# A change to a kernel

A Trainium2 kernel in raw Bass. Each change is traced through the code before it is run; then its result is given, and at the end why.

## The inputs

From the reference program:

~~~python
D_MODEL = 1024
BATCH = 1
SEQ = 512
DEPTH = 1
DEC_BATCH = 8
DEC_SEQ = 4
PAST_LEN = 4096
PAGE_SIZE = 128
N_MEM = 256
EPS = 1e-6
ML_HEADS = 4
ML_DH = D_MODEL // 8
ML_W = ML_HEADS * ML_DH
ML_CONV = 4
ML_CHUNK = 64
RW_DH = 64
RW_HEADS = (D_MODEL // 2) // RW_DH
RW_W = RW_HEADS * RW_DH
RW_LORA_W = 64
RW_LORA_A = 64
RW_LORA_G = 128
RW_IN = 3 * RW_W + RW_LORA_W + RW_LORA_A + RW_LORA_G
RW_GN_EPS = 64e-5
XA_HEADS = 4
XA_DH = D_MODEL // 8
XA_W = XA_HEADS * XA_DH
N_BRANCH = 3
BR_W = D_MODEL // 2
IN_W = 2 * ML_W + ML_W + ML_W + 2 * ML_HEADS + RW_IN + XA_W + N_BRANCH * D_MODEL
PK_HEADS = 8
PK_NKEYS = 128
PK_N_EXP = PK_NKEYS * PK_NKEYS
PK_DKEY = 256
PK_TOPK = 16
PK_BLOCK = 128
kernel_name = 'hybrid_mlstm_rwkv7_memattn_peer_step'
~~~

The reference program's inputs, by name, type and shape:

~~~text
x_prompt: float32 [1, 512, 1024]
x_sample: float32 [8, 4, 1024]
state_mlstm_C: float32 [1, 8, 4, 128, 128]
state_mlstm_n: float32 [1, 8, 4, 128]
state_mlstm_m: float32 [1, 8, 4]
state_mlstm_conv: float32 [1, 8, 3, 1024]
state_rwkv_S: float32 [1, 8, 8, 64, 64]
state_rwkv_shift: float32 [1, 8, 1792]
cache_mem_k: float32 [1, 8, 256, 4, 128]
cache_mem_v: float32 [1, 8, 256, 4, 128]
mem_prompt: float32 [1, 256, 1024]
norm_mix: float32 [1, 1024]
w_in: float32 [1, 1024, 7432]
ml_conv_w: float32 [1, 4, 1024]
ml_conv_b: float32 [1, 1024]
ml_gate_b: float32 [1, 8]
ml_norm_w: float32 [1, 512]
rw_mu: float32 [1, 1792]
rw_w0: float32 [1, 512]
rw_w2: float32 [1, 64, 512]
rw_a0: float32 [1, 512]
rw_a2: float32 [1, 64, 512]
rw_g2: float32 [1, 128, 512]
rw_kk: float32 [1, 512]
rw_ka: float32 [1, 512]
rw_rk: float32 [1, 8, 64]
rw_ln_w: float32 [1, 512]
rw_ln_b: float32 [1, 512]
mem_norm: float32 [1, 1024]
w_mk: float32 [1, 1024, 512]
w_mv: float32 [1, 1024, 512]
w_branch: float32 [1, 3, 512, 1024]
w_out: float32 [1, 1024, 1024]
norm_ffn: float32 [1, 1024]
pk_wq: float32 [1, 1024, 2048]
pk_k1: float32 [1, 128, 128]
pk_k2: float32 [1, 128, 128]
pk_u: float32 [1, 16384, 1024]
pk_v: float32 [1, 16384, 1024]
norm_final: float32 [1024]
~~~

## The kernel

This version passes the check below. Parts that the changes do not touch are left out, as marked.

~~~python
from contextlib import ExitStack
import concourse.bass as bass
from concourse import mybir
F32 = mybir.dt.float32
F32R = mybir.dt.float32r
U32 = mybir.dt.uint32
I32 = mybir.dt.int32
ALU = mybir.AluOpType
ACT = mybir.ActivationFunctionType
AX_X = mybir.AxisListType.X
P = 128
D = 1024
DT = D // P
TP = 512
NB, NS = 8, 4
TS = NB * NS
T = TP + TS
NTT = TP // P + 1
MH = 4
RH, RD = 8, 64
RP = RH // 2
CH = 64
NC = TP // CH
NMEM = 256
NRW = 14
PH, PK, NK = 8, 16, 128
# ... lines 27 to 37 left out
NSLOT = 4
# ... lines 39 to 47 left out
NCAND = sum(n * w for _, n, w in RUNS)
NGT = 128
ND = T - NGT
EB = 32
NEB = ND // EB
EQT = 4
NQT = NK // EQT
NOH = 4
NRING = 3
# ... lines 57 to 63 stand in the diff
FIN = {0: 5, 1: 5, 2: 7, 3: 8, 4: 9, 5: 10, 6: 6, 7: 6}
ACC_FROM = 16
HALF = T // 2
NCBLK = 2088
AREN = 28400
AREN2 = 19200
def product_order():
    o = ["ms0", "gi", "gf"] + [f"qk{n}" for n in range(8)] + [f"v{t}" for t in range(NTT)] + ["gt"]
# ... lines 72 to 82 left out
    inv = lambda i, j: [f"i{2 * i}_{j}", f"i{2 * i + 1}_{j}"]
# ... lines 84 to 86 left out
    for i in range(NC // 2):
        c, d, more = 2 * i, 2 * i + 1, i + 1 < NC // 2
# ... lines 89 to 103 left out
    for n in range(DT):
        for j in range(3):
            o += [f"gb{n}_{j}", f"gg{n}_{j}"]
# ... lines 107 to 111 left out
ORDER = product_order()
NO = {k: i for i, k in enumerate(ORDER)}
# ... lines 114 to 128 left out
def weight_stream():
# ... lines 130 to 137 left out
    for n in range(DT):
        for j in range(3):
            s += [(f"gb{n}_{j}", "w_branch", 4 * j, 4, n * P, P, f"gb{n}_{j}")]
            s += [(f"gg{n}_{j}", "w_in", 0, DT, OFF_GATE + j * D + n * P, P, f"gg{n}_{j}")]
    s += [(f"x{n}", "w_out", 0, DT, n * P, P, f"x{n}") for n in range(DT)]
    s += [(f"pq{i}", "wq", 0, DT, i * P, P, f"pq{i}") for i in range(16)]
    return s
WS = weight_stream()
# ... lines 146 to 154 stand in the diff
    return hots_slot(u) + 2
# ... lines 156 to 162 stand in the diff
def dot_slot(j):
    return min(s for s in range(NK) if dotted_by(s + 1) > j)
def gathered_by(e):
    return min(P, max(0, (e - ACC_FROM) * P // (NK - 2 - ACC_FROM)))
def bc(ap, axis, n):
    a = ap.unsqueeze(axis)
    shape = list(a.shape)
    shape[axis] = n
# ... lines 171 to 174 left out
    def __call__(self, ins, sem=None):
# ... lines 176 to 180 left out
def hybrid_layer(nc, a, o):
    ctx = ExitStack()
    with ctx:
        def sb(name, shape, dt=F32, stack=ctx):
            return stack.enter_context(nc.sbuf_tensor(name, shape, dt))
        sems = {}
        def S(name):
            if name not in sems:
                sems[name] = ctx.enter_context(nc.semaphore(name))
            return sems[name]
# ... lines 191 to 197 left out
        early = ExitStack()
        CBLK = sb("CBLK", [P, NCBLK], stack=early)
        HT = sb("HT", [P, DT, T], stack=early)
        W = sb("W", [P, NW, DT, P], stack=early)
        BR = sb("BR", [P, 12, T], stack=early)
        part = ExitStack()
        arena = sb("arena", [P, AREN], stack=part)
        part.close()
        SGB = sb("SGB", [P, 3, T], stack=part)
        TMP = sb("TMP", [P, 2, T], stack=part)
        YM = sb("YM", [P, 2, T], stack=part)
        DH, DL, YH, YL = [sb(n, [P, DT, T], F32R, part) for n in ("DH", "DL", "YH", "YL")]
        GWH, GWL = [sb(n, [P, 2, DT, P], F32R, part) for n in ("GWH", "GWL")]
        part.close()
        early.close()
        AX = sb("AX", [P, NAX, ND])
        IT = sb("IT", [P, 3, ND])
        WGT, GATG, ACTG = [sb(n, [P, P]) for n in ("WGT", "GATG", "ACTG")]
        EIDX = sb("EIDX", [P, 2, P], U32)
        GU = [sb(f"GU{i}", [P, D]) for i in range(NGU - 1)]
        spare = NCBLK + DT * T - NAX * ND - 3 * ND - 5 * P - (NGU - 1) * D
# ... lines 219 to 221 left out
        XH, XL = [sb(n, [P, DT, ND], F32R, part) for n in ("XH", "XL")]
        OH = sb("OH", [P, NOH, 2, 4, P], stack=part)
        part.close()
        sb("XHL", [P, 2 * DT * ND], stack=part)
        TQ = sb("TQ", [P, 4, D], stack=part)
        part.close()
        GROW = sb("GROW", [P, NGR, D], stack=part)
        ACC = sb("ACC", [P, 2, D], stack=part)
        part.close()
        YO = sb("YO", [P, DT, T], stack=part)
        part.close()
        sb("XHLOH", [P, 2 * DT * ND + NOH * 8 * P])
        RAW = sb("RAW", [P, NRING, DT * P])
        XTOK = sb("XTOK", [P, D])
        GU.append(sb(f"GU{NGU - 1}", [P, D]))
        arena2 = sb("arena2", [P, AREN2], stack=part)
        part.close()
        GST = sb("GST", [P, 2, P, EB])
        GQ = sb("GQ", [P, 2, NEB, EQT, EB])
        AIN = sb("AIN", [P, NAX, ND])
        WH, WL = [sb(n, [P, NRING, ND], F32R) for n in ("WH", "WL")]
        PS = ctx.enter_context(nc.psum_tensor("PS", [P, NSLOT, 2, 512], F32))
        def carve(at, *shapes, arena=arena):
            out = []
            for shape in shapes:
# ... lines 247 to 249 left out
                v = arena[:, at:at + n]
# ... lines 251 to 256 left out
            return out + [at]
        (blk, tri, rmask, low16, up16, upoff, id2, smask, slow, srm, bmask, bexp, reset, sel, used) = carve(
            0, (P,), (P,), (2, CH), (CH,), (CH,), (CH,), (CH,), (TS,), (TS,), (2, TS), (NB, TS), (NB,), (T,), (MH, P),
            arena=CBLK)
        assert used == NCBLK
        smask, slow, srm, bexp, sel = smask[0:TS], slow[0:TS], srm[0:2 * TS], bexp[0:2 * TS], sel[0:MH]
        low = 26336
        top = arena[:, low + D:low + 2 * D]
# ... lines 265 to 273 stand in the diff
                    (NTT, 3, MH), (8, 27), (8, 24), (NTT,), (NTT,), (NTT,), (NTT,), (TS,), (2,), (NB,), (1 + NB,), (NB,))
        CV = DD.rearrange("p a b -> p (a b)")[:, 0:2 * T].rearrange("p (a b) -> p a b", a=2)
        rows = BR[0:MH, 4:12]
        IR, FR, LR, FC, GR, MR, MT, EM = [rows[:, i, :] for i in range(8)]
        ONR, WG = EM, LR
        RW, AR, BK, ARS, BKS, G2, S0, ST, WE, WES, LO, SH, bt = carve(
            0, (NRW, T), (RP, NC, 2, CH), (RP, NC, 2, CH), (RP, 2, TS), (RP, 2, TS), (512,), (RP, NB, RD),
            (2, RP, RD), (RP, NC), (RP, NB), (NRW, 9), (NRW, NB))
        RPD, TW, LW, AG, KN, SQB, CC, EW, EN, EP, KPB, OMK, WA, _ = carve(
            bt, (2, 1 + TP + NB * 5), (T,), (T,), (T,), (T,), (T,), (T,), (T,), (T,), (T,), (T,), (RP,),
            (512,))
        ZB, AKM, RM, _ = carve(bt, (2, 9, RP, CH), (4, RP, CH), (4, 2, RP, CH))
        TR, U0S, US, INV, _ = carve(0, (2, 3, RP, CH), (RP, RD), (RP, RD), (4, RP, CH),
                                    arena=BR[:, 4:12].rearrange("p a b -> p (a b)"))
        ABS, QSS, MS, XS, AM, UVS, BKTS, UVE, _ = carve(
            bt, (RH, 2 * TS), (RH, TS), (RH, TS), (RH, TS), (2, RP, NB, TS), (RH, RD), (RP, P), (2, NB, RD))
        YC, YQ, _ = carve(bt, (T,), (T,))
        (MEM, MN, MKT, MV, PA, PAT, KB, VBM, XM, PM, PT3, c1, c2, c3, _) = carve(
# ... lines 292 to 294 left out
        (QT, SC, SC2, _) = carve(0, (3, T), (4, NTT, P), (4, NTT, P), arena=arena2)
        (V16, IX, IF, CAND, CAND2, EQ, TOP, PX, P8, P5, P3, P1, ROW0, ROWB, AFX, BFX, KSEL, GAT, e1, at2) = carve(
            2 * P * EB, (NPT, 16, PK), (NPT, 16, PK), (NPT, 16, PK), (PH, NCAND), (PH, NCAND), (2, P, PK), (PH, PK),
            (PH, PK), (P,), (P,), (P,), (P,), (P,), (P,), (2, P), (2, P), (2, P), (2, PH, PK), (PH,), arena=arena2)
# ... lines 299 to 302 left out
        gate_table = nc.dram_tensor("gate_table", [NQT, P, NEB * EQT * EB], F32, kind="Internal").ap()
        mm = S("mm")
# ... lines 305 to 307 left out
        def slot(key):
            return PS[:, SLOT[key]]
        def take(eng, key):
            eng.wait_ge(mm, NO[key] + 1)
# ... lines 312 to 325 left out
        def slot_free(eng, i):
            eng.wait_ge(ev[i], MADE[i])
# ... lines 328 to 334 left out
        def _(sp):
# ... lines 336 to 339 left out
            for i, (_, name, k0, nk, c0, wd, _) in enumerate(WS):
                if i >= NW:
                    sp.wait_ge(mm, NO[WS[i - NW][6]] + 1)
                src = a[name][k0 * P:(k0 + nk) * P, c0:c0 + wd].rearrange("(k p) n -> p k n", p=P)
                sp.dma_start(W[:, i % NW, 0:nk, 0:wd], src).then_inc(wl[i % NW], 16)
            sp.wait_ge(bar, 16)
            def load_raw(s):
                if s >= NRING:
                    sp.wait_ge(S("lo"), s - NRING + 1)
                src = a["uT"][:, s].rearrange("p k n -> p (k n)") if s < NK else a["vT"][:, s - NK]
# ... lines 350 to 352 left out
                sp.dma_start(gate_table[:, :, k * EQT * EB:(k + 1) * EQT * EB].rearrange("g p n -> p g n"),
                             GST[:, k % 2].rearrange("p (g e) t -> p g (e t)", e=EQT)).then_inc(S(f"gw{k % 2}"), 16)
            def load_act(e):
                sp.wait_ge(S(f"st{e % NAX}"), 16 * (e // NAX + 1))
                if e >= NAX:
                    sp.wait_ge(S("wlo"), e - NAX + 1)
                sp.dma_start(AIN[:, e % NAX], table_a[e]).then_inc(S(f"ain{e % NAX}"), 16)
            def load_gates(q):
# ... lines 361 to 367 stand in the diff
                if s in stores:
                    store_gates(stores[s])
            for i in range(2):
                sp.wait_ge(S(f"gw{i}"), 16 * ((NEB + 1 - i) // 2))
            for e in range(3):
                load_raw(NK + e)
                load_act(e)
# ... lines 375 to 387 left out
        def _(pool):
            step = Steps(pool, S("pl"))
            def fill(tile, value):
                step(pool.memset(tile, value))
            def turn_tiles(phase):
                first, n, depth = TILES[phase]
                for i in range(first, first + n + depth):
# ... lines 395 to 407 stand in the diff
                step(pool.affine_select(out=tile, in_=tile, compare_op=ALU.is_ge, fill=0.0, base=base,
                                        pattern=pattern, channel_multiplier=row))
            fill(ones[:], 1.0)
            pool.sem_inc(S("const"), 1)
            fill(ident[:], 0.0)
            step(pool.affine_select(out=ident[:], in_=ident[:], compare_op=ALU.not_equal, fill=1.0, base=0,
                                    pattern=[[-1, P]], channel_multiplier=1))
# ... lines 415 to 474 left out
            turn_tiles("M")
# ... lines 476 to 485 left out
                fill(RPD[:, i, 0:1], 0.0)
            fill(ST, 0.0)
            pool.sem_inc(S("const"), 1)
            for dst, src, n in ((SH, "shT", "in0"), (WA, "wa", "in1"), (G2, "g2", "in2"), (S0, "s0T", "in3")):
                pool.dma_start(dst, a[src]).then_inc(S(n), 16)
            turn_tiles("R")
            pool.wait_ge(S("rwin"), 2 * NRW)
# ... lines 493 to 498 stand in the diff
            barrier(pool, 2)
            pool.dma_start(MEM, a["memT"].rearrange("(k p) t -> p k t", p=P)).then_inc(S("in0"), 16)
            for r in range(2):
                if r:
                    turn_tiles("A")
                for h in (2 * r, 2 * r + 1):
                    if r:
                        pool.wait_ge(mm, NO[f"ds{h - 2}"] + 1)
                    pool.dma_start(KB[:, h % 2], a["memkT"][:, h]).then_inc(S(f"ldk{h % 2}"), 16)
                for h in (2 * r, 2 * r + 1):
                    if r:
                        pool.wait_ge(mm, NO[f"do{h - 2}"] + 1)
# ... lines 511 to 516 left out
            turn_tiles("G")
            barrier(pool, 4)
            pool.dma_start(KSEL, a["keysT"]).then_inc(S("in1"), 16)
            turn_tiles("Q")
# ... lines 521 to 542 left out
        def _(act):
# ... lines 544 to 593 left out
            for t in range(NTT):
                _, m = tcols(t)
# ... lines 596 to 654 left out
            def inverse_copy(c, i):
                key = f"i{c}_{i}"
# ... lines 657 to 679 left out
            for i in range(NC // 2):
                c, d, more = 2 * i, 2 * i + 1, i + 1 < NC // 2
# ... lines 682 to 712 left out
            for h in range(MH):
# ... lines 714 to 716 left out
                if h:
                    act.wait_ge(mm, NO[f"ao{h - 1}"] + 1)
# ... lines 719 to 728 left out
            def weight_high(i):
                w = WNO[SPLIT[i]]
                act.wait_ge(wl[w % NW], 16 * (w // NW + 1))
                if i >= 2:
                    act.wait_ge(mm, NO[SPLIT[i - 2]] + 1)
# ... lines 734 to 756 left out
            for i in range(2 * PH + 1):
                if i < 2 * PH:
# ... lines 759 to 765 left out
                if i:
# ... lines 767 to 772 left out
                    if full_tiles + 1 < NPT:
                        m = PTILES[NPT - 1][1]
                        f(SC[0:m, q % 4, NPT - 1, :], ps[0:m, 1, P:2 * P], ACT.Copy)
# ... lines 776 to 779 left out
            def high(s):
# ... lines 781 to 783 left out
                elif s == 0:
                    act.wait_ge(mm, NO["pq15"] + 1)
# ... lines 786 to 791 left out
            def gelu(e):
# ... lines 793 to 795 left out
                nc.scalar.activation(AX[:, e % NAX], PS[:, e % NRING, 0, 0:ND], ACT.Gelu).then_inc(S("af"), 1)
# ... lines 797 to 807 left out
            def gated_hots(u):
                act.wait_ge(S("oheq"), u + 1)
                for x in range(4):
                    hot = OH[:, u % NOH, 1, x]
                    ins = nc.scalar.activation(hot, hot, ACT.Copy, scale=IT[:, 2, 4 * u + x:4 * u + x + 1])
                ins.then_inc(S("oh1"), 1)
            def copy_unit(u):
                k = u // 8
                if u % 8 == 0 and k >= 2:
                    act.wait_ge(S(f"gw{k % 2}"), 16 * (k // 2))
                act.wait_ge(S("ohf"), u + 1)
                nc.scalar.activation(GST[:, k % 2, :, (u % 8) * 4:(u % 8 + 1) * 4].rearrange("p n t -> p t n"),
                                     PS[:, 3, u % 2].rearrange("p (t n) -> p t n", t=4), ACT.Copy).then_inc(S("ge"), 1)
            high(0)
            high(1)
            for s in range(2 * NK):
                if s + 2 < 2 * NK:
                    high(s + 2)
                    if s + 2 >= NK:
                        weighted_high(s + 2 - NK)
                if 1 <= s <= NK:
                    gelu(s - 1)
                if 2 <= s <= NK:
                    store_act(s - 2)
                if s == NK:
                    store_act(NK - 1)
# ... lines 834 to 843 stand in the diff
            act.wait_ge(S("fin"), 1)
            table_for_root(ones[:, 0:1])
            for i, k in enumerate((0, 1, 6, 7, 2, 3, 4, 5)):
                act.wait_ge(S("fin"), FIN[k])
                nc.scalar.activation(YO[:, k, :], XT[:, k, :], ACT.Square).then_inc(S("sqk"), 1)
            root(3, T)
        @block.tensor
        def _(pe):
# ... lines 852 to 860 left out
            def mul(out, lhsT, rhs, first=True, last=True):
                return nc.tensor.matmul(out, lhsT, rhs, start=first, stop=last)
            def turn(out, in_):
                n = in_.shape[0]
                return nc.tensor.transpose(out, in_, ident[0:n, 0:n])
# ... lines 866 to 869 left out
            def both(ps, lhs, src, nk, m=P, cols=((0, HALF), (HALF, HALF)), ready=None):
                for part, (c0, n) in enumerate(cols):
                    for k in range(nk):
                        if ready is not None and part == 0:
                            pe.wait_ge(S("hn"), ready + k + 1)
                        ins = mul(ps[0:m, part, 0:n], lhs(k), src(k)[:, c0:c0 + n], k == 0, k == nk - 1)
# ... lines 876 to 880 left out
            def exact(out, w, x, first, last):
                (wh, wlo), (xh, xlo) = w, x
                for c in range(2):
                    mul(out[:, c, 0:HALF], wh, xh[:, c * HALF:(c + 1) * HALF], first, False)
# ... lines 885 to 907 left out
            for t in range(NTT):
                c0, m = tcols(t)
                ps = room(f"v{t}")
                for c in range(4):
                    w = weights(f"v{c}")
                    for k in range(DT):
                        ins = mul(ps[0:m, 0, c * P:(c + 1) * P], HT[:, k, c0:c0 + m], w[:, k, :], k == 0, k == DT - 1)
# ... lines 915 to 918 left out
            for t in range(NTT):
                c0, m = tcols(t)
                for i, r in enumerate((GR, EM, WG)):
                    ins = turn(ps[0:m, 0, (t * 3 + i) * MH:(t * 3 + i + 1) * MH], r[:, c0:c0 + m])
            ins.then_inc(mm, 1)
            def keys_turned(h):
# ... lines 925 to 929 left out
                for t in range(NTT):
                    c0, m = tcols(t)
                    ins = turn(ps[0:m, t // 4, (t % 4) * P:(t % 4 + 1) * P], QK[:, MH + h, c0:c0 + m])
                ins.then_inc(mm, 1)
            def scores(h, i):
                qh, kh = QK[:, h, :], QK[:, MH + h, :]
                ps = room(f"s{h}_{i}")
# ... lines 937 to 944 left out
            for h in range(MH):
# ... lines 946 to 974 left out
                for t in range(NTT):
                    c0, m = tcols(t)
                    ins = turn(ps[:, t // 4, (t % 4) * P:(t % 4) * P + m], HH[0:m, t, :])
# ... lines 978 to 1022 left out
            def inverse(c, i):
# ... lines 1024 to 1033 left out
                ps = room(f"i{c}_{i}")
# ... lines 1035 to 1094 left out
            for i in range(NC // 2):
                c, d, more = 2 * i, 2 * i + 1, i + 1 < NC // 2
# ... lines 1097 to 1116 left out
            pe.wait_ge(S("stnew"), NC)
# ... lines 1118 to 1143 left out
            for p in range(RP):
                ins = turn(ps[0:2 * TS, 0, p * P:(p + 1) * P], BKS[:, p].rearrange("p a b -> p (a b)"))
# ... lines 1146 to 1220 left out
            for h in range(MH):
# ... lines 1222 to 1225 left out
                for s in range(2):
                    for t in range(4):
                        ins = turn(ps[:, s, t * P:(t + 1) * P], PA[:, h % 2, t, s * P:(s + 1) * P])
# ... lines 1229 to 1244 left out
            for s in range(2):
                ins = turn(ps[:, 0, s * P:(s + 1) * P], PA[:, 0, 0, s * P:(s + 1) * P])
# ... lines 1247 to 1264 left out
            for n in range(DT):
                for j in range(3):
                    project(f"gb{n}_{j}", lambda k: BR[:, 4 * j + k, :], 4)
                    if n + j == 0:
                        pe.wait_ge(S("dlo"), 1)
                    project_split(f"gg{n}_{j}", DH, DL)
# ... lines 1271 to 1282 left out
            for i in range(2 * PH + 1):
                if i < 2 * PH:
                    project(f"pq{i}", ht, ready=None if i else 2 * DT)
                if i == 0:
                    ps = room("xt")
                    for k in range(DT):
                        ins = turn(ps[:, k // 4, (k % 4) * P:(k % 4 + 1) * P], HT[:, k, ND:T])
                    ins.then_inc(mm, 1)
                if i:
                    pe.wait_ge(S("pqe"), i)
                    ps = room(f"ps{i - 1}")
                    for t, (c0, m) in enumerate(PTILES):
                        r, at = score_at(t)
                        ins = mul(ps[0:m, r, at:at + P], QT[:, (i - 1) % 3, c0:c0 + m], KSEL[:, (i - 1) % 2, :])
                    ins.then_inc(mm, 1)
            def first_products(s):
# ... lines 1299 to 1301 left out
                else:
                    slot_free(pe, s)
                ps = PS[:, s % NRING, 0, 0:ND]
# ... lines 1305 to 1310 left out
            def second_products(e):
# ... lines 1312 to 1314 left out
                for d in (6, 7, 4, 5, 0, 1, 2, 3):
                    if e == 0 and d < 6 and d % 2 == 0:
                        pe.wait_ge(S("af"), NK - 2 + {4: 0, 0: 1, 2: 2}[d])
                    ps = PS[:, d // 2, d % 2, 0:ND]
                    vh, vl = [x[:, s % NRING, d * P:(d + 1) * P] for x in (HI, LO_)]
                    mul(ps, vh, WH[:, e % NRING], e == 0, False)
                    mul(ps, vh, WL[:, e % NRING], False, False)
                    ins = mul(ps, vl, WH[:, e % NRING], False, e == NK - 1)
                ins.then_inc(S("pu"), 1)
# ... lines 1324 to 1336 stand in the diff
                    ins = mul(PS[:, 3, u % 2, x * P:(x + 1) * P], OH[:, u % NOH, 0, x], OH[:, u % NOH, 1, x])
                ins.then_inc(S("ohf"), 1)
            pe.wait_ge(S("xsplit"), 1)
# ... lines 1340 to 1346 stand in the diff
            pe.wait_ge(S("ge"), 8 * NEB)
            for e in range(NK):
                second_products(e)
            pe.wait_ge(S("fin"), 2)
            pe.wait_ge(S("accsum"), 1)
            for k in range(DT):
                ins = turn(PS[:, 0, k // 4, (k % 4) * NGT:(k % 4 + 1) * NGT], ACC[0:NGT, 0, k * P:(k + 1) * P])
                if k % 4 == 3:
                    ins.then_inc(S("accT"), 1)
            pe.wait_ge(S("fin"), 4)
            for i, k in enumerate((0, 1, 6, 7, 2, 3, 4, 5)):
                pe.wait_ge(S("sqk"), i + 1)
                for c in range(2):
                    ins = mul(PS[:, 3, c, 0:HALF], ones[:], YO[:, k, c * HALF:(c + 1) * HALF], i == 0, i == DT - 1)
            ins.then_inc(S("ms3"), 1)
        @block.vector
        def _(dve):
# ... lines 1364 to 1375 left out
            def copy(out, x, sem=None):
                step(dve.tensor_copy(out, x), sem)
# ... lines 1378 to 1381 left out
            def turn_tile(phase):
                i, (first, n, depth) = turned_tiles[0], TILES[phase]
                assert first <= i < first + n
                turned_tiles[0] += 1
                dve.wait_ge(S(f"tin{i % 2}"), 16 * (i // 2 + 1))
                k = i - depth
                if k >= first:
                    dve.wait_ge(S(f"tout{k % 2}"), 64 * (k // 2 + 1))
                x, y = tile_in[phase][(i - first) % depth], tile_out[phase][(i - first) % depth]
                dve.transpose(y.rearrange("p (b k r) -> p b k r", b=4, k=DT), x.rearrange("p (k b r) -> p b k r", k=DT, b=4)
                              ).then_inc(S("tr"), 1)
            def norm(i, src, dst, g, n):
                if n == T:
                    full(f"ms{i}", lambda x: dve.tensor_scalar(halves(rstd), x, 1.0 / D, EPS, ALU.mult, ALU.add))
                else:
                    ps = take(dve, f"ms{i}")
                    give(dve, dve.tensor_scalar(rstd[:, 0:n], ps[:, 0, 0:n], 1.0 / D, EPS, ALU.mult, ALU.add), f"ms{i}")
# ... lines 1399 to 1417 left out
            copy(fs[:, :, 0], lf[:, :, 0])
# ... lines 1419 to 1429 left out
            copy(MO[0:MH, 0:1], MT[:, TP - 1:TP])
            copy(MO[0:MH, 1:1 + NB], MT[:, TP:T].rearrange("p (b t) -> p b t", b=NB)[:, :, NS - 1], S("gates"))
            tt(EI[0:MH].rearrange("p (b t) -> p b t", b=NB), bc(M0[0:MH], 2, NS), ms_, ALU.subtract, S("gi"))
            for n in range(8):
# ... lines 1434 to 1436 left out
                q = QKP[:, n, 3 + TP:].rearrange("p (b t) -> p b t", b=NB)
                cp = CV[:, n % 2, 0:TP]
                cs = CV[:, n % 2, TP:T].rearrange("p (b t) -> p b t", b=NB)
                ts(cp, QKP[:, n, 0:TP], v("conv_w", n), ALU.mult, v("conv_b", n), ALU.add)
                ts(cs, q[:, :, 0:4], v("conv_w", n), ALU.mult, v("conv_b", n), ALU.add)
                for j in range(1, 4):
                    stt(cp, QKP[:, n, j:j + TP], v("conv_w", 8 * j + n), cp, ALU.mult, ALU.add)
# ... lines 1444 to 1450 stand in the diff
            give(dve, dve.tensor_copy(GTM[0:TS, 4], ps[0:TS, 0, 4 * 3 * MH:5 * 3 * MH].rearrange("p (b c) -> p b c", b=3)),
                 "gt")
            def exponents(h):
                dve.wait_ge(S("mbr"), h + 1)
                mb = MB[:, h % 2]
                for i in range(4):
                    ts(DD[:, i, i * P:TP], mb[:, i * P:TP], GTM[:, i, 0, h:h + 1], ALU.subtract, 0.0, ALU.max, S("dd"))
# ... lines 1458 to 1465 left out
            def weigh(h, i):
                dve.wait_ge(S("ddx"), 5 * h + i + 1)
                ps = take(dve, f"s{h}_{i}")
# ... lines 1469 to 1472 left out
                give(dve, dve.scalar_tensor_tensor(out=DD[:, i, i * P:TP], in0=ps[:, 0, 0:TP - i * P], scalar=SCALE,
                                                   in1=DD[:, i, i * P:TP], op0=ALU.mult, op1=ALU.mult), f"s{h}_{i}")
                dve.tensor_tensor(DD[:, i, i * P:(i + 1) * P], DD[:, i, i * P:(i + 1) * P], tri[:], ALU.mult)
            def turned(h):
                dve.wait_ge(S("so"), h + 1)
                ps = take(dve, f"t{h}")
                for part, (c0, n) in enumerate(COLS):
                    c = slice(c0, c0 + n)
                    ins = dve.scalar_tensor_tensor(out=BR[:, h, c], in0=ps[:, part, 0:n], scalar=v("ml_norm", h),
# ... lines 1482 to 1484 left out
            for h in range(MH):
# ... lines 1486 to 1511 left out
                tt(HH, NU[:, :, 0:P], bc(s1, 2, P))
                tally(s2, HH)
                ts(s2, s2, 1.0 / P, ALU.mult)
                tt(HH, HH, bc(s2, 2, P), ALU.subtract)
                tt(SQ, HH, HH)
                tally(s3, SQ)
                ts(s3, s3, 1.0 / P, ALU.mult, EPS, ALU.add)
# ... lines 1519 to 1525 stand in the diff
                n = RSEQ[i]
                dve.wait_ge(S("rwin"), 2 * i + 2)
                r = RPD[:, i % 2, :]
                q = r[:, 1 + TP:].rearrange("p (b t) -> p b t", b=NB)
                o1, o2 = RW[:, n, 0:TP], RW[:, n, TP:T].rearrange("p (b t) -> p b t", b=NB)
                dve.tensor_tensor(o1, r[:, 0:TP], r[:, 1:1 + TP], ALU.subtract)
                tt(o2, q[:, :, 0:4], q[:, :, 1:5], ALU.subtract)
# ... lines 1533 to 1537 left out
            for p in range(RP):
# ... lines 1539 to 1559 left out
                chunks = lambda x: x[:, 0:TP].rearrange("p (c t) -> p c t", c=NC)
# ... lines 1561 to 1565 left out
                copy(WE[:, p, :], chunks(EW)[:, :, CH - 1])
                copy(WES[:, p, :], EW[:, TP:T].rearrange("p (b t) -> p b t", b=NB)[:, :, NS - 1])
# ... lines 1568 to 1589 left out
            def inverse_sum(c, i):
                z, key = c % 2, f"i{c}_{i}"
# ... lines 1592 to 1610 left out
            def chunk_state(c):
                ps = take(dve, f"st{c}")
                new = ST[:, (c + 1) % 2]
                if c:
                    dve.wait_ge(mm, NO[f"y{c - 1}"] + 1)
# ... lines 1616 to 1622 left out
            for i in range(NC // 2):
                c, d, more = 2 * i, 2 * i + 1, i + 1 < NC // 2
                nxt = lambda j: [inverse_sum(c + 2 + z, j) for z in range(2) if more]
                if more:
                    chunk_start(c + 2)
                chunk_u(c)
                if more:
                    chunk_start(d + 2)
# ... lines 1631 to 1643 stand in the diff
            sl = slice(0, TS)
            ps = take(dve, "abs")
            give(dve, dve.tensor_tensor(split(ABS[0:2 * TS]), banks(ps, 2 * TS, 2 * TS),
                                        bc(bc(srm[:].rearrange("p a b -> p (a b)"), 1, RP), 1, 2), ALU.mult), "abs")
            ps = take(dve, "nts")
            give(dve, dve.tensor_tensor(split(QSS[sl]), banks(ps, TS, TS), bc(bc(slow[:], 1, RP), 1, 2), ALU.mult), "nts")
            tt(XS[sl], ABS[sl, :, 0:TS], bc(ident[sl, sl], 1, RH), ALU.add, S("sinv"))
            ps = take(dve, "is1")
            give(dve, dve.tensor_copy(MS[sl], bank(ps, 0, TS)), "is1")
            dve.sem_inc(S("sinv"), 1)
            ps = take(dve, "is2")
            give(dve, dve.tensor_tensor(XS[sl], XS[sl], bank(ps, 0, TS), ALU.add), "is2")
            ps = take(dve, "vts")
            give(dve, dve.tensor_copy(UVS[TS:2 * TS], ps[TS:2 * TS, 0, :].rearrange("p (h n) -> p h n", h=RH)), "vts")
            ps = take(dve, "bts")
            give(dve, dve.tensor_copy(BKTS[0:2 * TS], ps[0:2 * TS, 0, :].rearrange("p (h n) -> p h n", h=RP)), "bts")
            for x in range(2):
# ... lines 1661 to 1672 stand in the diff
            give(dve, dve.tensor_tensor(ysm, ysm, ps[:, 1, 0:RP * TS].rearrange("p (a b) -> p a b", a=RP), ALU.add), "ys")
            dve.sem_inc(S("ysum"), 1)
            for p in range(RP):
                for x in range(2):
                    tt(UVE[0:2 * TS, x], bc(UVS[0:2 * TS, 2 * p + x, :], 1, NB), bc(bexp[:], 2, RD),
                       sem=S("uve") if x else None)
                ps = take(dve, f"ss{p}")
                give(dve, dve.tensor_tensor(S0[:, p], ps[:, 0, :].rearrange("p (a b) -> p a b", a=NB), S0[:, p], ALU.add),
                     f"ss{p}")
                tt(S0[:, p], S0[:, p], bc(WES[:, p, :], 2, RD), sem=S("s0new"))
            for p in range(RP):
# ... lines 1684 to 1691 stand in the diff
                tt(YC, YC, RW[:, p, :], ALU.add)
                full(f"g{p}", lambda x: dve.tensor_tensor(halves(BR[:, 4 + p, :]), x, halves(YC), ALU.mult))
            barrier(dve, 2)
            dve.wait_ge(S("in0"), 48)
            norm(1, MEM, MN, "mem_norm", NMEM)
            def below_max(i, q, src):
                tally(c1[:, 0:q], src, ALU.max)
                ins = dve.tensor_tensor(PA[:, i % 2, 0:q], src, bc(c1[:, 0:q], 2, NMEM), ALU.subtract)
# ... lines 1700 to 1702 left out
                    step(ins)
                dve.sem_inc(S("sx"), 1)
            def normalise(i, q):
                pa = PA[:, i % 2, 0:q]
                dve.wait_ge(S("sxe"), i + 1)
                tally(c2[:, 0:q], pa)
                step(dve.reciprocal(c2[:, 0:q], c2[:, 0:q]))
                tt(pa, pa, bc(c2[:, 0:q], 2, NMEM), sem=S("soft"))
# ... lines 1711 to 1717 stand in the diff
                    ps = take(dve, f"as{h}")
                    below_max(h, 4, ps.rearrange("p a (b n) -> p (a b) n", b=2))
                if h:
                    normalise(h - 1, 4)
                    turn_tile("A")
            for h in range(MH):
                ps = take(dve, f"ds{h}")
                q = slice(h * TS, (h + 1) * TS)
                give(dve, dve.tensor_copy(PA[q, 0, 0, :], ps[q, 0, 0:NMEM]), f"ds{h}")
            below_max(MH, 1, PA[:, 0, 0:1, :])
            normalise(MH, 1)
            ps = take(dve, "dt")
            give(dve, dve.tensor_copy(PT3, ps[:, 0, 0:2 * P].rearrange("p (a b) -> p a b", a=2)), "dt")
            for s in range(2):
                for h in range(MH):
                    tt(PM[:, s, h], bc(PT3[:, s, h * TS:(h + 1) * TS], 1, NB), bmask[:],
                       sem=S("masked") if s * h == MH - 1 else None)
            barrier(dve, 3)
            def weight_rest(i):
                dve.wait_ge(S("gwhi"), i + 1)
# ... lines 1738 to 1743 left out
            for k in range(DT):
                dve.wait_ge(S("dhi"), k + 1)
                ins = dve.tensor_tensor(DL[:, k, :], HT[:, k, :], DH[:, k, :].bitcast(F32), ALU.subtract)
            ins.then_inc(S("dlo"), 1)
            for i in range(3 * DT):
                n, j = i // 3, i % 3
                weight_rest(i + 1)
                dve.wait_ge(S("sgb"), i + 1)
# ... lines 1752 to 1763 stand in the diff
                turn_tile("G")
                n = i - 3 * DT - 1
                full(f"x{n}", lambda x: dve.tensor_tensor(halves(XT[:, n, :]), x, halves(XT[:, n, :]), ALU.add))
            turn_tile("G")
            n = DT - 1
            full(f"x{n}", lambda x: dve.tensor_tensor(halves(XT[:, n, :]), x, halves(XT[:, n, :]), ALU.add))
            barrier(dve, 4)
            norm(2, XT, HT, "norm_ffn", T)
            def top16(sets):
                for x, _, vals, _ in sets:
                    ins = dve.max(vals[:, 0:8], x)
                step(ins)
                for x, y, vals, _ in sets:
                    ins = dve.match_replace(y, vals[:, 0:8], x, LOW)
                step(ins)
                for _, y, vals, _ in sets:
                    ins = dve.max(vals[:, 8:16], y)
                step(ins)
                for x, y, vals, idx in sets:
# ... lines 1783 to 1798 stand in the diff
                dve.tensor_tensor(LO_[:, s % NRING], RAW[:, s % NRING], HI[:, s % NRING].bitcast(F32),
                                  ALU.subtract).then_inc(S("lo"), 1)
            def weigh_act(e):
                dve.wait_ge(S(f"ain{e % NAX}"), 16 * (e // NAX + 1))
                if e % EQT == 0:
                    q = e // EQT
                    dve.wait_ge(S(f"lg{q % 2}"), 16 * (q // 2 + 1))
                x = AIN[:, e % NAX].rearrange("p (a t) -> p a t", t=EB)
# ... lines 1807 to 1811 left out
            def candidate_sums(t):
# ... lines 1813 to 1821 left out
                for h in range(PH):
                    ins = dve.max(TOP[0:m, h, 0:8], CAND[0:m, h])
                step(ins)
            def candidate_rest(t):
                m = PTILES[t][1]
                for h in range(PH):
                    ins = dve.match_replace(CAND2[0:m, h], TOP[0:m, h, 0:8], CAND[0:m, h], LOW)
                step(ins)
                for h in range(PH):
                    ins = dve.max(TOP[0:m, h, 8:16], CAND2[0:m, h])
                step(ins)
            def candidate_places(t):
                m = PTILES[t][1]
                for h in range(PH):
# ... lines 1836 to 1838 left out
            def candidate_rows(t):
# ... lines 1840 to 1853 left out
                copy(AFX[0:m, t % 2], p1)
                copy(BFX[0:m, t % 2], flat)
# ... lines 1856 to 1872 left out
            def place_keys(t):
                m = PTILES[t][1]
                ifv = IF[0:m, t].rearrange("p (h s) k -> p h s k", s=2)
                for i in range(2):
                    e4 = EQ[0:m, i].rearrange("p (h k) a -> p h k a", h=PH)
# ... lines 1878 to 1886 left out
                dve.tensor_reduce(AFX[0:m, b], EQ[0:m, 0], AX_X, ALU.add)
                step(dve.tensor_reduce(BFX[0:m, b], EQ[0:m, 1], AX_X, ALU.add), S("picks"))
                if t == 0:
                    dve.tensor_copy(GATG[0:m], GAT[0:m, b].rearrange("p a b -> p (a b)"))
                    dve.scalar_tensor_tensor(out=ROW0[0:m], in0=AFX[0:m, b], scalar=P, in1=BFX[0:m, b], op0=ALU.mult, op1=ALU.add)
                    stt(ROWB[0:m], BFX[0:m, b], P, AFX[0:m, b], ALU.mult, ALU.add)
                    dve.tensor_copy(EIDX[0:m, 0], ROW0[0:m]).then_inc(S("eidx"), 1)
                    dve.tensor_copy(EIDX[0:m, 1], ROWB[0:m]).then_inc(S("eidx"), 1)
# ... lines 1895 to 1901 stand in the diff
            def one_hots(u):
                if u >= NOH:
                    dve.wait_ge(S("ohf"), u + 1 - NOH)
                for i in range(2):
                    ins = dve.tensor_tensor(OH[:, u % NOH, i], bc(iota[:], 1, 4), bc(IT[:, i, 4 * u:4 * u + 4], 2, P), ALU.is_equal)
                ins.then_inc(S("oheq"), 1)
            def dot(j):
# ... lines 1909 to 1922 left out
                if j < 2:
                    dve.tensor_scalar(acc, row, WGT[0:NGT, j:j + 1], None, ALU.mult).then_inc(S("acc"), 1)
                else:
                    dve.wait_ge(S("acc"), j - 1)
                    dve.scalar_tensor_tensor(out=acc, in0=row, scalar=WGT[0:NGT, j:j + 1], in1=acc, op0=ALU.mult,
                                             op1=ALU.add).then_inc(S("acc"), 1)
            low_part(0)
# ... lines 1930 to 1935 stand in the diff
                    low_part(s + 2)
# ... lines 1937 to 1943 stand in the diff
                            top_part(t, part)
                for u in units_at(hots_slot, s):
                    one_hots(u)
                for j in range(dotted_by(s), dotted_by(s + 1) if s < NK else 0):
                    dot(j)
                for j in range(gathered_by(e), gathered_by(e + 1)):
                    accumulate(j)
# ... lines 1951 to 1953 left out
            def land(d):
                x = XT[:, d, 0:ND]
                dve.tensor_tensor(x, x, PS[:, d // 2, d % 2, 0:ND], ALU.add).then_inc(S("fin"), 1)
# ... lines 1957 to 1959 left out
            for i in range(2):
                dve.wait_ge(S("accT"), i + 1)
                x = XT[:, 4 * i:4 * i + 4, ND:T]
                dve.tensor_tensor(x, x, PS[:, 0, i, 0:4 * NGT].rearrange("p (a n) -> p a n", a=4), ALU.add).then_inc(S("fin"), 1)
# ... lines 1964 to 1966 left out
            step(dve.tensor_scalar(halves(rstd), PS[:, 3, :, 0:HALF], 1.0 / D, EPS, ALU.mult, ALU.add))
# ... lines 1968 to 1972 left out
OUTS = {"yT": (D, T), "cn": (P, MH, P + 1), "cns": (P, MH, NB, P + 1), "m": (MH, 1 + NB), "conv": (P, 8, 27),
        "S": (P, RP, RD), "Ss": (P, RP, NB, RD), "shift": (P, NRW, 9), "mk": (P, MH, NMEM), "mv": (P, 2, 512)}
def kernel(**inputs):
# ... lines 1976 to 1987 left out
    data = {
        "xT": np.concatenate([x["x_prompt"][0].T, x["x_sample"].reshape(TS, D).T], 1),
# ... lines 1990 to 2003 left out
        "w_branch": w1["w_branch"].reshape(3 * 512, D), "w_out": w1["w_out"], "wq": w1["pk_wq"],
        "keysT": np.stack([w1["pk_k1"].T, w1["pk_k2"].T], 1),
        "uT": w1["pk_u"].reshape(P, NK, DT, P).transpose(3, 1, 2, 0),
        "vT": w1["pk_v"].reshape(P, NK, D),
# ... lines 2008 to 2024 left out
    outs = (
        y[:TP].reshape(1, TP, D), y[TP:].reshape(NB, NS, D),
# ... lines 2027 to 2033 left out
~~~

## The check

Each version is built for the chip and then run in the instruction-level simulator with its race detector on. The run must end, and the outputs must be finite and agree with the reference within bounds. A version can fail by a data race, a semaphore race, a deadlock, NaN or inf, wrong values, a read of memory that it has not written, or a refusal by the build. The simulator fills memory that was never written with NaN and refuses most reads of bytes that still belong to an earlier tile. The race detector takes semaphore waits and drains, with what follows from them, as order. Queue order serves between TensorE's matmuls and transposes, except in the row-tile case below; on another engine it does not order a compute instruction's write after an earlier compute instruction's read, whatever the distance. It also counts as data races, when nothing orders them, two engines on one PSUM bank and 32-partition quadrant, reads included; two matmuls from different row tiles of one tiling mode into one bank and quadrant; and two Pool instructions in which different Q7 cores both read or both write the same 16 partitions, the cores being counted from each operand's start partition. A wait on an engine's compute instruction covers its earlier compute instructions. Most reads of SBUF or PSUM bytes last written under another tensor's name are refused, padding included.

## Change 1, to the kernel above

~~~diff
--- before.py
+++ after.py
@@ -57,7 +57,7 @@
 NAX = 4
 NGR = 6
 NGU = 3
-TILES = {"M": (0, 18, 1), "R": (18, 16, 1), "A": (34, 10, 2), "G": (44, 56, 2), "Q": (100, 28, 2)}
+TILES = {"M": (0, 13, 1), "R": (13, 4, 1), "N": (17, 10, 2), "A": (27, 11, 2), "G": (38, 58, 2), "Q": (96, 32, 2)}
 assert sum(n for _, n, _ in TILES.values()) == NK
 PTILES = [(ND, NGT)] + [(c, min(P, ND - c)) for c in range(0, ND, P)]
 NPT = len(PTILES)
@@ -146,9 +146,9 @@
 WNO = {w[0]: i for i, w in enumerate(WS)}
 SPLIT = [f"gg{n}_{j}" for n in range(DT) for j in range(3)] + [f"x{n}" for n in range(DT)]
 def part_slot(t, part):
-    return 2 + 10 * t + part
+    return 6 + 10 * t + part
 def hots_slot(u):
-    return part_slot(NPT - 1, 7) + 4 + u * 58 // (8 * NEB)
+    return part_slot(1, 7) + 11 + u * 84 // (8 * NEB)
 def units_slot(u):
     return hots_slot(u) + 1
 def copy_slot(u):
@@ -156,7 +156,7 @@
 def units_at(slot_of, s):
     return [u for u in range(8 * NEB) if slot_of(u) == s]
 def dotted_by(s):
-    first, even, early = part_slot(0, 7) + 5, part_slot(NPT - 1, 7) + 5, 16
+    first, even, early = part_slot(0, 7) + 5, part_slot(NPT - 1, 7) + 3, 12
     if s < even:
         return max(0, s - first) * early // (even - first)
     return min(P, early + (s - even) * (P - early) // (NK - 2 - even))
@@ -265,9 +265,10 @@
         chunk_rest = BR[:, 4:12].rearrange("p a b -> p (a b)")[:, 3 * D:4 * D]
         tile_in = {"M": [arena[:, low:low + D]], "R": [chunk_rest],
                    "A": [arena[:, low - D:low], arena[:, low:low + D]], "Q": [TQ[:, 0], TQ[:, 1]]}
-        tile_out = {"M": [top], "R": [arena[:, AREN - D:AREN]], "A": [top, arena[:, low - 2 * D:low - D]],
-                    "G": [top, CBLK[:, 0:D]], "Q": [TQ[:, 2], TQ[:, 3]]}
-        tile_in["G"] = tile_in["A"]
+        tile_out = {"M": [top], "R": [arena[:, AREN - D:AREN]], "A": [top, CBLK[:, NCBLK - D:NCBLK]],
+                    "Q": [TQ[:, 2], TQ[:, 3]]}
+        tile_in["N"] = tile_in["G"] = tile_in["A"]
+        tile_out["N"] = tile_out["G"] = tile_out["A"]
         (QKP, QK, VX, SO, CN, CO, MB, DD, DS, NU, HH, SQ, KW, VB, QM, QS, GTM, CT, CHI, s1, s2, s3, s4, EI, GB, M0, MO, EIL,
          _) = carve(0, (8, 3 + TP + NB * 7), (8, T), (NTT, MH, 129), (MH, T), (MH, NB, 129), (MH, 129), (2, T + TS),
                     (4, 512), (TS,), (NTT, 129), (NTT, P), (NTT, P), (NTT, P), (NB, 129), (NB, TS), (TS,),
@@ -361,7 +362,7 @@
                 if q >= 2:
                     sp.wait_ge(S("gm"), EQT * (q - 1))
                 sp.dma_start(GQ[:, q % 2].rearrange("p a b c -> p (a b c)"), gate_table[q]).then_inc(S(f"lg{q % 2}"), 16)
-            stores = {copy_slot(8 * k + 7) + 6: k for k in range(NEB)}
+            stores = {copy_slot(8 * k + 7) + 4: k for k in range(NEB)}
             assert len(stores) == NEB and max(stores) < NK
             for s in range(NK):
                 load_raw(s)
@@ -395,13 +396,14 @@
                     k = i - depth
                     if k >= first:
                         pool.wait_ge(S("tr"), k + 1)
+                    if i < first + n:
+                        pool.dma_start(tile_in[phase][(i - first) % depth], a["uT"][:, i].rearrange("p k n -> p (k n)")
+                                       ).then_inc(S(f"tin{i % 2}"), 16)
+                    if k >= first:
                         rows, turned = u_rows[k].rearrange("(b c) q x -> q c b x", b=4), tile_out[phase][(k - first) % depth]
                         for q in range(4):
                             pool.dma_start(rows[q], turned[32 * q:32 * q + 32].rearrange("c (b x) -> c b x", b=4)
                                            ).then_inc(S(f"tout{k % 2}"), 16)
-                    if i < first + n:
-                        pool.dma_start(tile_in[phase][(i - first) % depth], a["uT"][:, i].rearrange("p k n -> p (k n)")
-                                       ).then_inc(S(f"tin{i % 2}"), 16)
                 for i in range(2):
                     pool.wait_ge(S(f"tout{i}"), 64 * ((first + n + 1 - i) // 2))
             def keep(tile, pattern, base, row):
@@ -493,6 +495,8 @@
             pool.dma_start(o["shift"], LO).then_inc(S("out"), 16)
             pool.wait_ge(S("stnew"), NC)
             pool.dma_start(o["S"], ST[:, NC % 2]).then_inc(S("out"), 16)
+            pool.wait_ge(mm, NO[f"y{NC - 1}"] + 1)
+            turn_tiles("N")
             pool.wait_ge(S("s0new"), RP)
             pool.dma_start(o["Ss"], S0).then_inc(S("out"), 16)
             pool.wait_ge(S("out"), 112)
@@ -834,10 +838,10 @@
                 for t in range(NPT):
                     if s == part_slot(t, 5):
                         exp_gates(t)
+                for u in units_at(copy_slot, s):
+                    copy_unit(u)
                 for u in units_at(hots_slot, s):
                     gated_hots(u)
-                for u in units_at(copy_slot, s):
-                    copy_unit(u)
                 for g in range(P // EB):
                     if s == dot_slot(EB * (g + 1) - 1) + 1:
                         picked(g)
@@ -1324,13 +1328,13 @@
             def turn_picks(t):
                 m = PTILES[t][1]
                 pe.wait_ge(S("picks"), t + 1)
-                if t <= 2:
-                    slot_free(pe, 3)
                 for i, x in enumerate((AFX[:, t % 2], BFX[:, t % 2], GAT[:, t % 2].rearrange("p a b -> p (a b)"))):
-                    ins = turn(PS[:, 3, t % 2, i * P:i * P + m], x[0:m, :])
+                    ins = turn(PS[:, t % 2, 1, i * P:i * P + m], x[0:m, :])
                 ins.then_inc(S("rows"), 1)
             def gate_unit(u):
                 pe.wait_ge(S("oh1"), u + 1)
+                if u < 2:
+                    slot_free(pe, 3)
                 if u >= 2:
                     pe.wait_ge(S("ge"), u - 1)
                 for x in range(4):
@@ -1340,7 +1344,7 @@
             for s in range(NK):
                 first_products(s)
                 for t in range(1, NPT):
-                    if s == part_slot(t, 7) + 1:
+                    if s == part_slot(t, 7) + 2:
                         turn_picks(t)
                 for u in units_at(units_slot, s):
                     gate_unit(u)
@@ -1444,7 +1448,7 @@
                     stt(cs, q[:, :, j:j + 4], v("conv_w", 8 * j + n), cs, ALU.mult, ALU.add,
                         sem=S("cv") if j == 3 else None)
                 turn_tile("M")
-            for _ in range(6):
+            for _ in range(5):
                 turn_tile("M")
             ps = take(dve, "gt")
             copy(GTM[:, 0:4], ps[:, 0, 0:4 * 3 * MH].rearrange("p (a b c) -> p a b c", a=4, b=3))
@@ -1519,7 +1523,6 @@
                 step(dve.reciprocal(s3, s3), S("hv"))
                 dve.wait_ge(S("hs"), h + 1)
                 tt(HH, HH, bc(s3, 2, P), sem=S("hnorm"))
-                turn_tile("M")
             turned(MH - 1)
             barrier(dve, 1)
             def shift(i):
@@ -1631,13 +1634,10 @@
                 chunk_uu(c)
                 nxt(2)
                 chunk_state(c)
-                turn_tile("R")
                 chunk_u(d)
                 nxt(4)
-                turn_tile("R")
                 chunk_uu(d)
                 chunk_state(d)
-                turn_tile("R")
                 for j in (6, 9, 10):
                     nxt(j)
                 turn_tile("R")
@@ -1661,12 +1661,14 @@
                 for p in range(RP):
                     tt(AM[:, x, p], bc(ARS[:, p, x, :], 1, NB), bmask[:])
             dve.sem_inc(S("svbk"), 1)
+            turn_tile("N")
             ps = take(dve, "us")
             give(dve, dve.tensor_copy(split(UVE[sl, 0]), banks(ps, TS, RD)), "us")
             dve.sem_inc(S("su"), 1)
             ps = take(dve, "uus")
             give(dve, dve.tensor_copy(UVS[sl], ps[sl, 0, :].rearrange("p (h n) -> p h n", h=RH)), "uus")
             dve.sem_inc(S("su"), 1)
+            turn_tile("N")
             ps = take(dve, "ys")
             dve.wait_ge(S("yev"), NC + 1)
             ysm = RW[:, 4:8, TP:T]
@@ -1684,8 +1686,10 @@
                 full(f"ym{p}", lambda x: dve.scalar_tensor_tensor(out=halves(YC), in0=x, scalar=-1.0 / RD,
                                                                       in1=halves(RW[:, 4 + p, :]), op0=ALU.mult, op1=ALU.add))
                 tt(YQ, YC, YC, sem=S("yq"))
+                turn_tile("N")
                 full(f"yv{p}", lambda x: dve.tensor_scalar(halves(rstd), x, 1.0 / RD, GN_EPS, ALU.mult, ALU.add))
                 step(dve.reciprocal(rstd[:], rstd[:]), S("yv"))
+                turn_tile("N")
                 dve.wait_ge(S("ysq"), p + 1)
                 tt(YC, YC, rstd[:])
                 ts(YC, YC, v("ln_w", p), ALU.mult, v("ln_b", p), ALU.add)
@@ -1711,7 +1715,7 @@
             dve.wait_ge(S("xq"), MH)
             for h in range(MH):
                 tt(XM[:, h], bc(XQ[:, h, TP:T], 1, NB), bmask[:], sem=S("masked") if h == MH - 1 else None)
-            for _ in range(6):
+            for _ in range(7):
                 turn_tile("A")
             for h in range(MH + 1):
                 if h < MH:
@@ -1752,12 +1756,16 @@
                 dst = TMP[:, i % 2, :] if j else YM[:, n % 2, :]
                 full(f"gb{n}_{j}", lambda x: dve.tensor_tensor(halves(dst), x, halves(SGB[:, i % 3, :]), ALU.mult))
                 dve.sem_inc(S("gated"), 1)
-                turn_tile("G")
+                if i < 22:
+                    turn_tile("G")
                 if j:
                     tt(YM[:, n % 2, :], YM[:, n % 2, :], dst, ALU.add, S("merged") if j == 2 else None)
                 if i and j == 0:
                     merged_rest(n - 1)
-                turn_tile("G")
+                if i < 22:
+                    turn_tile("G")
+                if i in (5, 8, 11, 14, 17, 20):
+                    turn_tile("G")
             merged_rest(DT - 1)
             for i in range(3 * DT + 1, len(SPLIT)):
                 weight_rest(i)
@@ -1783,16 +1791,18 @@
                     dve.max_index(idx[:, 0:8], vals[:, 0:8], x)
                     ins = dve.max_index(idx[:, 8:16], vals[:, 8:16], y)
                 return ins
-            for i in range(2 * PH):
+            def choose(i):
                 dve.wait_ge(S("sce"), i + 1)
                 step(top16([(SC[0:m, i % 4, t, :], SC2[0:m, i % 4, t, :],
                              V16[0:m, t, i, :], IX[0:m, t, i, :]) for t, (_, m) in enumerate(PTILES)]), S("scf"))
+            for i in range(2 * PH - 2):
+                choose(i)
                 if 1 <= i <= DT:
                     dve.wait_ge(S("xhi"), i)
                     ins = dve.tensor_tensor(XL[:, i - 1, :], HT[:, i - 1, 0:ND], XH[:, i - 1, :].bitcast(F32), ALU.subtract)
                     if i == DT:
                         ins.then_inc(S("xsplit"), 1)
-                for _ in range(2 if i < 14 else 0):
+                for _ in range(3 if i in (0, 1, 2, 3) else 2):
                     turn_tile("Q")
             def low_part(s):
                 dve.wait_ge(S("hi"), s + 1)
@@ -1895,7 +1905,7 @@
             def pick_rows(t):
                 c0, m = PTILES[t]
                 dve.wait_ge(S("rows"), t)
-                copy(IT[:, :, c0:c0 + m], PS[:, 3, t % 2, 0:3 * P].rearrange("p (a b) -> p a b", a=3)[:, :, 0:m])
+                copy(IT[:, :, c0:c0 + m], PS[:, t % 2, 1, 0:3 * P].rearrange("p (a b) -> p a b", a=3)[:, :, 0:m])
             def top_part(t, part):
                 (candidate_sums, candidate_rest, candidate_places, candidate_rows, candidate_cols, place_hots, place_keys,
                  picks)[part](t)
@@ -1930,6 +1940,8 @@
             low_part(1)
             for s in range(2 * NK):
                 e = s - NK
+                if s in (0, 2):
+                    choose(2 * PH - 2 + s // 2)
                 if e + 2 >= 0 and e + 2 < NK:
                     weigh_act(e + 2)
                 if s + 2 < 2 * NK:
@@ -1937,7 +1949,7 @@
                 if e + 2 >= 0 and e + 2 < NK:
                     weighted_low(e + 2)
                 for t in range(NPT):
-                    if t and s == part_slot(t, 7) + 3:
+                    if t and s == part_slot(t, 7) + 4:
                         pick_rows(t)
                     for part in range(8):
                         if s == part_slot(t, part):
~~~

### Trace

1. Hunks in order.
 - `TILES`: M, R, A, G, Q resized, new phase N; semaphores `tin`, `tout`, `tr`.
 - `part_slot` starts at 6; `hots_slot` is based on tile 1 with spread 84; `dotted_by` has a new split.
 - `tile_in`/`tile_out`: second A and G output becomes `CBLK[:, NCBLK - D:NCBLK]`; N shares A's buffers.
 - SP: `stores` at +4 instead of +6. Pool: the load is issued before the store; new `y7` wait and `turn_tiles("N")`.
 - ACT: `copy_unit` before `gated_hots`.
 - PE: `turn_picks` goes to `PS[:, t % 2, 1]`, `slot_free(pe, 3)` moves to `gate_unit`, turn at +2.
 - DVE: `turn_tile` calls moved, `choose` split out, `pick_rows` at +4 from the new bank.

2. Do tile counts match? Starts are 0, 13, 17, 27, 38, 96 and the sizes 13+4+10+11+58+32 = 128. DVE calls: M 8+5 = 13. R one per pair of chunks = 4. N 2 + 4·2 = 10. A 7 + 4 = 11. G 22·2 + 6 + 8 = 58, the 8 being `range(25, 32)` plus one. Q over 14 passes 4·3 + 10·2 = 32. All equal.

3. Does issuing the load before the store in Pool lose an order? At depth 2, pass i waits `tr >= k + 1` with k = i-2, so the input buffer for i has been read. Then it loads i and stores k. The DVE transpose of i waits `tout{k % 2}` at `64 * (k // 2 + 1)` before reusing the output. At depth 1 the load of i waits for transpose i-1. A `tin` parity has one load outstanding, since load i-2 was consumed before load i. The four stores of k+2 start only after transpose k+2, which waited for store k, so no early increments fill a count. Order holds; the last passes only store.

4. Phase N memory. `low` = 26336, so the inputs are arena 25312..27360 and `top` is 27360..28384. What lives there? RW to SH end at bt = 19694. ZB ends at 24302, AKM at 25326, RM at 27374. So N overwrites the end of AKM and all of RM. Pool waits `stnew` NC and then `mm` at `NO["y7"] + 1`. RM feeds the chunk products by its shape, and a wait on that matmul covers earlier TensorE reads. The lines using RM are left out. The preparation tiles (EP, KPB, OMK, WA) are older still and feed those products.
 Live during N: ABS to UVE, 512+256·3+2048+512+512+1024 from 19694 = 25070, below 25312. YC and YQ end at 20782. S0 and ST are below bt. No overlap.

5. The second N output, CBLK 1064..2088. The carve gives blk 0, tri 128, rmask 256, low16 384, up16 448, upoff 512, id2 576, smask 640, slow 672, srm 704, bmask 768, bexp 1024, reset 1032, sel 1576. Only most of reset and sel are lost. Printed later reads are `bexp` (to 1032), `bmask` (to 1024), `slow` and `srm`; all lie below 1064. Reset's and sel's readers are in left-out lines; sel's four-row shape fits the mLSTM heads, before barrier 1. Ordering of the write: the transpose follows `tin`, which follows Pool's `y7` wait. The name CBLK is kept. G formerly wrote CBLK 0..1024, also in the early tensor; `AX` takes those bytes only after barrier 4, which follows Pool's last `tout` wait.

6. Can N deadlock? DVE's first call comes after `svbk`. Pool by then has finished R, waits `rwin`, `stnew`, `y7`, none of which needs a later DVE instruction unless `y7` were placed after `us`; the printed `chunk_state` waits on `y{c-1}` inside the loop, and PE waits `stnew` directly after its loop. `s0new` is waited on after N; its increments fall between DVE's second and third N calls, so neither blocks the other. A: seven calls, then the last at h = 4, before `ds0` on DVE; Pool loads heads 2 and 3's `memkT` only after A, while `ds2` comes later. Fits.

7. R's remaining calls use `chunk_rest`, BR offset 3072; TR+U0S+US+INV = 1536+256+256+1024 = 3072. No overlap.

8. `choose(14)` and `choose(15)` now run at s = 0 and 2. Could ACT be stuck before? It produces `sce` 16 inside its own score loop; with four SC buffers the last score needs about `scf` 12, and DVE has run `choose(13)`. DVE's `low_part(0)` and `low_part(1)` wait on `high(0)`, `high(1)`, which follow that loop. XL is handled at i = 1..8, inside 14 passes. The first consumer, `top_part(0, 0)`, is at slot 6. SC and SC2 end at 1632+2560+2560 = 6752 of arena2, under GST (8192 words), which is first written at slot 36, behind `ohf`, `oh1`, `oheq` of DVE. Closed.

9. Slots. `hots_slot(0)` = 23+11 = 34; `hots_slot(103)` = 34+83 = 117; the copy is at 119 and the last store at 123 < 128, 13 distinct. `pick_rows(1..4)` run at 27, 37, 47, 57. First units needing them: u = 0 at 34, u = 32 at 59, u = 64 at 34+51 = 85, u = 96 at 34+77 = 111. IT is written before each.

10. One-hots now begin while tiles 2 to 4 are still being selected. Does GST touch their data? V16 onward starts at `2 * P * EB` = 8192, exactly past GST. GQ, AIN and WH cover those bytes, but gates load after the stores and WH from s = 126; the last part is at 53. OH shares TQ's bytes: DVE's slot 34 follows `dot(0)` at slot 21, whose gather Pool presumably issues after Q's final `tout` waits; the gather lines are left out.

11. PSUM. Tile 1 writes slot 1 bank 1, tile 2 slot 0 bank 1, then again. `first_products` uses bank 0 of slots 0 to 2, so gelu reads other banks. Is bank 1 free of old readers? The branch `slot_free(pe, s)` at s = 0, 1 precedes the turn at slot 25. `turn_picks(3)` waits `picks >= 4`, after DVE's `pick_rows(1)`. `turn_picks` outputs reach 3·128 of 512 columns. Slot 3 is first used by `gate_unit`, with `slot_free` for both banks. `second_products` at d = 1, 3 follows `ge` 104, which reaches back through `oheq` to `pick_rows(4)`. No bank has two engines.

12. Unit pipeline. ACT in slot s copies units hot at s-2; PE did them in s-1 and needed `oh1` from s-2 and copies of u-2, all earlier in ACT's order. DVE `one_hots(u)` needs unit u-4, at least three slots back. `copy_unit(8k)` needs store k-2, on SP at about three slots before; SP's `load_raw(c + 4)` needs only `lo` of DVE slot c-1, and ACT slot c needs raw c+2. No cycle.

13. `dotted_by`: first 18, even 56; at 55 it is 11, at 56 it is 12, and `dotted_by(126)` = 128, so `dot_slot(127)` = 125. EIDX is ready at slot 13, the first dot is at 21. `AFX[t % 2]` is rewritten at slot 29+10t, after `pick_rows(t)` at 17+10t.

14. No fault stands. The riskiest new access is the N tiles over RM and over reset/sel; `pool.wait_ge(mm, NO[f"y{NC - 1}"] + 1)` closes the first, and the CBLK offsets the second as far as printed. The residual doubt is in left-out readers. The forecast is a pass.

Verdict before the run: it passes the check (chance of passing: 82 in 100).

### Result

The version passed the check. It also gave the right result on a Trainium2 chip.

## Why change 1 passed

A near version failed with a data race:

~~~text
RaceCondition: Single-core race (core 0)
WRITE(arena) without proper synchronization with prior op READ(arena) which is PE instruction #2810, but this WRITE is only synchronized with PE instructions through #2807. The current op is SDMA packets on SWDGE queue 0 (qPoolDynamic) engines 0,1,2,3,4,5,6,7,8,9,10,11,12,13,14,15 (#95 on engine 0).
Prior Instruction I-10539 :  PE Matmult out=[dt.float32@PS_set+2048:[[4096, 64], [1, 64]]] in=[dt.float32@arena_set+26862:[[28400, 64], [1, 64]], dt.float32@BR_set+3968:[[6528, 64], [1, 64]]] start_tensor_calc=False stop_tensor_calc=False tile_size=(64, 64) tile_position=(0, 0) 
[cut]
~~~

From that version to this one:

~~~diff
--- before.py
+++ after.py
@@ -58,5 +58,5 @@
 NGR = 6
 NGU = 3
-TILES = {"M": (0, 12, 1), "R": (12, 4, 1), "N": (16, 10, 2), "A": (26, 14, 2), "G": (40, 56, 2), "Q": (96, 32, 2)}
+TILES = {"M": (0, 13, 1), "R": (13, 4, 1), "N": (17, 10, 2), "A": (27, 11, 2), "G": (38, 58, 2), "Q": (96, 32, 2)}
 assert sum(n for _, n, _ in TILES.values()) == NK
 PTILES = [(ND, NGT)] + [(c, min(P, ND - c)) for c in range(0, ND, P)]
@@ -496,4 +496,5 @@
             pool.wait_ge(S("stnew"), NC)
             pool.dma_start(o["S"], ST[:, NC % 2]).then_inc(S("out"), 16)
+            pool.wait_ge(mm, NO[f"y{NC - 1}"] + 1)
             turn_tiles("N")
             pool.wait_ge(S("s0new"), RP)
@@ -1448,5 +1449,5 @@
                         sem=S("cv") if j == 3 else None)
                 turn_tile("M")
-            for _ in range(4):
+            for _ in range(5):
                 turn_tile("M")
             ps = take(dve, "gt")
@@ -1728,6 +1729,4 @@
                 q = slice(h * TS, (h + 1) * TS)
                 give(dve, dve.tensor_copy(PA[q, 0, 0, :], ps[q, 0, 0:NMEM]), f"ds{h}")
-                if h + 1 < MH:
-                    turn_tile("A")
             below_max(MH, 1, PA[:, 0, 0:1, :])
             normalise(MH, 1)
@@ -1766,5 +1765,5 @@
                 if i < 22:
                     turn_tile("G")
-                if i in (6, 10, 14, 18):
+                if i in (5, 8, 11, 14, 17, 20):
                     turn_tile("G")
             merged_rest(DT - 1)
~~~

The place most likely to break is phase N's first loads. `tile_in["N"]` is A's pair, `arena[:, low - D:low]` and `arena[:, low:low + D]`, words 25312 to 27360. `bt` recounts to 19694, so RM occupies 25326 to 27374. The first two loads have no `tr` wait of their own phase, so only what Pool waited for earlier orders them after the RM readers.

`pool.wait_ge(mm, NO[f"y{NC - 1}"] + 1)` supplies that order: a wait on an engine's compute instruction covers its earlier compute instructions, as the check states. The near version lacked this line and had only `pool.wait_ge(S("stnew"), NC)`. Its message says the DMA write was ordered through PE #2807, while matmul #2810 still read arena at 26862. That is 25326 + 1536, the start of `RM[3]`, inside the second N buffer. Its BR operand at 3968 is 2176 + 1792, the start of US. So it is likely chunk 7's `y` product; that code is left out. The other printed hunks move tile counts.

In the kernel before the change, R's `arena[:, AREN - D:AREN]` began at 27376, past RM, and its input lay in BR; A loaded only after `barrier(pool, 2)`.

The trace in hindsight. Step 4 decided it: it found N's buffers over RM and named the `y7` wait, though that RM feeds these products was a guess from its shape; the message's address bears it out. Step 12 is false in one number: "needs unit u-4, at least three slots back". The `ohf` increment comes at `hots_slot + 1`, so it can be two back: u = 4 is hot at 37, unit 0 is multiplied at 35. The wait still closes. Steps 5 (readers of reset and sel), 10 (Q's end before the gather) and 11 (`slot_free` branch) rested partly on left-out lines; the pass settles them for the simulator, and the chip gave the right result.

To carry over. When tile loads are moved earlier into a phase whose scratch shares their buffers, compute the overlap in words and check that the loading queue is ordered after the last TensorE reader, by a wait or a drain or what follows from them, since a wait on an earlier product such as the state update does not cover it.
